# Hybrid mLSTM and retention mixer with convolutional gated FFN and norms

A Trainium2 kernel in Tile, and a series of changes to it. Each change is traced through the code, then its result is given.

The kernel normalises a 1040-token residual held in SBUF, runs eight heads (four mLSTM, four retention) chunk by chunk, and adds each head's output projection into `resid`. TensorE mostly multiplies fp32 values split into `hi` and `lo` parts; ScalarE and VectorE empty PSUM and GpSimd helps with the splits. Weights are loaded and split by an ordered list of `units`, which `need` issues a few entries ahead of use. The FFN runs eleven block pairs, each with seven products over plain and combined half-sequence blocks for up and gate, a three-tap convolution, Silu, the gate multiply and a down projection into `resid`. Order between engines comes from dependencies tracked on tiles, and pool tags bound how many tiles live at once.

## The inputs

The reference program's inputs, by name, type and shape:

~~~text
x: float32 [1, 1024, 1024]
meta_tokens: float32 [16, 1024]
norm_mix_g: float32 [1, 1024]
w_in: float32 [1, 1024, 6152]
ml_conv_w: float32 [1, 4, 1024]
ml_b_i: float32 [1, 4]
ml_b_f: float32 [1, 4]
ml_norm_g: float32 [1, 1024]
rt_norm_g: float32 [1, 1024]
w_out: float32 [1, 2048, 1024]
norm_ffn_g: float32 [1, 1024]
w_up: float32 [1, 1024, 2816]
w_gate: float32 [1, 1024, 2816]
ffn_conv_w: float32 [1, 3, 2816]
w_down: float32 [1, 2816, 1024]
norm_final_g: float32 [1024]
~~~

## The kernel

This version passes the check below.

~~~python
import math
from contextlib import ExitStack
import numpy as np
import concourse.bass as bass
import concourse.tile as tile
from concourse import mybir
from concourse._compat import with_exitstack
F32 = mybir.dt.float32
F32R = mybir.dt.float32r
AF = mybir.ActivationFunctionType
ALU = mybir.AluOpType
PS = bass.MemoryType.PSUM
DR = bass.MemoryType.DRAM
P = 128
D = 1024
KB = D // P
META = 16
SEQ = 1024
T = META + SEQ
KEEP = 14
H = 4
DV = 256
FF = 2816
NFB = FF // P
NPAIR = NFB // 2
HB = 4 * P
XW = SEQ // 2 + 2
EPS = 1e-6
NEG = -1e30
KSCALE = 128.0 ** -0.5
UN = 4 * 264
CH = [(0, META)] + [(META + i * P, P) for i in range(SEQ // P)]
NCH = len(CH)
R36 = NCH * H
PIECES = [(0, 400, (0, 1, 2, 3)), (400, 784, (4, 5, 6)), (784, 1040, (7, 8))]
WMAX = 400
def piece_of(c):
    for i, (_, _, cs) in enumerate(PIECES):
        if c in cs:
            return i
def log_gamma():
    return np.log1p(-np.exp2(-(5.0 + np.arange(H, dtype=np.float64))))
V_MIX, V_FFN, V_FIN, V_MLG, V_RTG, V_CONV, V_FCONV, V_BI, V_BF = 0, 8, 16, 24, 32, 40, 72, 138, 139
V_N = 140
C_ID, C_M01, C_GV, C_GV0, C_EPS = 0, 128, 256, 260, 264
C_N = 268
@with_exitstack
def body(ctx, tc, h_in, vecs, cst, mask_in, rot, w_v0, w_v, w_fm, w_out, w_up, w_gate, w_down, out):
    nc = tc.nc
    lg = log_gamma()
    per = ctx.enter_context(tc.tile_pool(name="per", bufs=1))
    wraw = ctx.enter_context(tc.tile_pool(name="wraw", bufs=2))
    wsp = ctx.enter_context(tc.tile_pool(name="wsp", bufs=3))
    tmp = ctx.enter_context(tc.tile_pool(name="tmp", bufs=2))
    spare = {}
    def spare_tile(kind, name):
        if isinstance(spare[kind], list):
            spare[kind].append(spare[kind].pop(0))
            return spare[kind][-1]
        pool, tag, bufs, n = spare[kind]
        return pool.tile([P, n], F32, tag=tag, name=name, bufs=bufs)
    ps = ctx.enter_context(tc.tile_pool(name="ps", bufs=1, space=PS))
    dram = ctx.enter_context(tc.tile_pool(name="dram", bufs=1, space=DR))
    vec = per.tile([P, V_N], F32, name="vec")
    cs = per.tile([P, C_N], F32, name="cs")
    resid = per.tile([P, KB, T], F32, name="resid")
    uhf = per.tile([P, KB * T], F32R, name="uhf")
    ulf = per.tile([P, KB * T], F32R, name="ulf")
    uh, ul = (x.rearrange("p (k t) -> p k t", k=KB) for x in (uhf, ulf))
    mixed = ExitStack()
    mxp = mixed.enter_context(tc.tile_pool(name="mxp", bufs=1, side="right"))
    mh = mxp.tile([P, 2, T - KEEP], F32R, name="mh")
    ml = mxp.tile([P, 2, T - KEEP], F32R, name="ml")
    epsc = per.tile([P, 1], F32, name="epsc")
    Rb = per.tile([P, T], F32, name="Rb")
    ident = cs[:, C_ID:C_ID + P]
    NP = [(0, 144), (144, 400), (400, 784), (784, 1040)]
    nc.sync.dma_start(resid[:, :, 0:144], h_in[:, :, 0:144])
    nc.sync.dma_start(vec, vecs)
    nc.vector.memset(epsc, EPS)
    nc.scalar.activation(Rb[:, 0:1], epsc, AF.Square)
    PSB = {"pp": 3, "sA": 2, "num": 1, "upd": 1, "tr": 1}
    def pp(name, tag="pp"):
        return ps.tile([P, 512], F32, tag=tag, name=name, bufs=PSB[tag])
    units = []
    ready = {}
    issued = [0]
    def unit(key, src, n, eng="pool"):
        units.append((key, src, n, eng))
    def raw_tile(nm):
        return wraw.tile([P, UN], F32, tag="raw", name="raw_" + nm)
    def split_tiles(nm):
        return [wsp.tile([P, UN], F32R, tag=t, name=f"{t}_{nm}") for t in ("hi", "lo")]
    def issue(upto):
        while issued[0] < min(upto, len(units)):
            u = units[issued[0]]
            issued[0] += 1
            if callable(u[1]):
                ready[u[0]] = u[1]()
                continue
            key, src, n, eng = u
            nm = "_".join(str(k) for k in key)
            raw = raw_tile(nm)
            sub = 4 if key[:2] == ("v", 0) else 1
            cuts = [n * i // sub for i in range(sub + 1)]
            for c0, c1 in zip(cuts, cuts[1:]):
                nc.sync.dma_start(raw[:, c0:c1], src[:, c0:c1])
            hi, lo = split_tiles(nm)
            for i, (c0, c1) in enumerate(zip(cuts, cuts[1:])):
                e = nc.vector if eng == "dve" and i % 2 == 0 else nc.gpsimd
                nc.scalar.copy(hi[:, c0:c1], raw[:, c0:c1])
                e.tensor_tensor(lo[:, c0:c1], raw[:, c0:c1], hi[:, c0:c1].bitcast(F32), ALU.subtract)
            ready[key] = (hi, lo, raw)
    order = {}
    def need(key, ahead):
        if not order:
            order.update({u[0]: i for i, u in enumerate(units)})
        issue(order[key] + 1 + ahead)
        return ready[key]
    def u_v(h):
        for half in range(2):
            if h == 0:
                unit(("v", 0, half), w_v0[half], 4 * 264, eng="dve")
            else:
                unit(("v", h, half), w_v[h - 1, half], 4 * 256, eng="dve" if half else "pool")
    def u_f(h, kind, eng="pool"):
        j = {"q": 0, "k": 1, "o": 2}[kind]
        for b in range(2 if kind == "o" else 1):
            unit((kind, h, b), w_fm[h, j + b], D, eng=eng)
    def u_wo(h):
        for j in range(2):
            unit(("w", h, j), w_out[h, j], D)
    u_v(0)
    u_f(0, "q")
    u_f(0, "k")
    for h in range(8):
        u_f(h, "o")
        if h:
            u_wo(h - 1)
        if h < 7:
            u_v(h + 1)
            u_f(h + 1, "q")
            u_f(h + 1, "k")
    u_wo(7)
    fpool = []
    fraws = {}
    fseq = [(kind, i) for i in range(NPAIR) for kind in ("up", "ga", "dn")]
    fsrc = {"up": w_up, "ga": w_gate, "dn": w_down}
    def fetch(u):
        if u >= len(fseq) or u in fraws:
            return
        kind, i = fseq[u]
        r = []
        for j in range(2):
            nm = f"{kind}{i}_{j}"
            t = raw_tile(nm) if u % 2 == 0 else fpool[0].tile([P, 2 * HB], F32, tag="fraw", name="fraw_" + nm, bufs=2)
            nc.sync.dma_start(t[:, :2 * HB], fsrc[kind][i, j])
            r.append((t[:, :HB], t[:, HB:2 * HB], t[:, :2 * HB]))
        fraws[u] = r
    def fsplit(nm, srcs):
        hi, lo = split_tiles(nm)
        o = 0
        for x in srcs:
            n = x.shape[1]
            nc.scalar.copy(hi[:, o:o + n], x)
            nc.gpsimd.tensor_tensor(lo[:, o:o + n], x, hi[:, o:o + n].bitcast(F32), ALU.subtract)
            o += n
        return hi, lo
    def fstep(u, s):
        kind, i = fseq[u]
        nm = f"{kind}{i}_{s}"
        fetch(u)
        (a11, a12, r0), (a21, a22, r1) = fraws[u]
        if s:
            fetch(u + 1)
        if kind == "dn":
            return fsplit(nm, [(r0, r1)[s]])
        if s == 0:
            return fsplit(nm, [r0])
        if s == 1:
            s1 = fpool[0].tile([P, HB], F32, tag="s1", name="s1_" + nm, bufs=1)
            fraws[u, "s1"] = s1
            nc.vector.tensor_tensor(s1, a21, a22, ALU.add)
            nc.vector.tensor_tensor(a21, a21, a11, ALU.subtract)
            nc.vector.tensor_tensor(a11, a11, s1, ALU.subtract)
            return fsplit(nm, [a11, a21])
        if s == 2:
            return fsplit(nm, [a22, fraws[u, "s1"]])
        nc.vector.tensor_tensor(a12, a12, a11, ALU.add)
        return fsplit(nm, [a12])
    for u, (kind, i) in enumerate(fseq):
        for s in range(2 if kind == "dn" else 4):
            units.append(((kind, i, s), lambda u=u, s=s: fstep(u, s)))
    def gained(kb, t0, t1, gcol, dve=False):
        g = vec[:, gcol + kb:gcol + kb + 1]
        if dve:
            nc.vector.tensor_scalar(uh[:, kb, t0:t1], resid[:, kb, t0:t1], g, None, ALU.mult)
        else:
            nc.scalar.activation(uh[:, kb, t0:t1], resid[:, kb, t0:t1], AF.Copy, scale=g)
        nc.vector.scalar_tensor_tensor(ul[:, kb, t0:t1], resid[:, kb, t0:t1], g, uh[:, kb, t0:t1].bitcast(F32), ALU.mult, ALU.subtract)
    def squares(ss, kb, t0, t1, nm, eng=None):
        n = t1 - t0
        dst = ss if kb == 0 else spare_tile("sq", f"sq{nm}_{kb}")
        nc.scalar.activation(dst[:, :n], resid[:, kb, t0:t1], AF.Square)
        if kb:
            (eng or nc.vector).tensor_tensor(ss[:, :n], ss[:, :n], dst[:, :n], ALU.add)
    def squares2(ss, t0, t1, nm):
        n = t1 - t0
        sq = [None] * KB
        for kb in (0, 4, 1, 5, 2, 6, 3, 7):
            sq[kb] = ss if kb == 0 else spare_tile("sq", f"sq{nm}_{kb}")
            nc.scalar.activation(sq[kb][:, :n], resid[:, kb, t0:t1], AF.Square)
            if kb % 4:
                e, b = (nc.vector, ss) if kb < 4 else (nc.gpsimd, sq[4])
                e.tensor_tensor(b[:, :n], b[:, :n], sq[kb][:, :n], ALU.add)
        nc.vector.tensor_tensor(ss[:, :n], ss[:, :n], sq[4][:, :n], ALU.add)
    def sumsq(nm):
        return spare_tile("ss", "ss" + nm)
    def rms(ss, t0, t1, nm, col, rb, ptags=("tr", "num")):
        n = t1 - t0
        subs = []
        o = 0
        if t0 < META:
            subs.append((0, META - t0))
            o = META - t0
        while o < n:
            subs.append((o, min(P, n - o)))
            o += P
        ns = len(subs)
        pc = ps.tile([P, 512], F32, tag=ptags[0], name="pc" + nm)
        for i, (o, w) in enumerate(subs):
            nc.tensor.matmul(pc[:w, i:i + 1], ss[:, o:o + w], cs[:, C_M01 + P - 1:C_M01 + P], start=True, stop=True)
        i0 = 1 if subs[0][1] < P else 0
        if i0:
            w = subs[0][1]
            nc.scalar.activation(col[:w, 0:1], pc[:w, 0:1], AF.Sqrt, bias=epsc[:w], scale=1.0 / D)
            nc.vector.reciprocal(col[:w, 0:1], col[:w, 0:1])
        nc.scalar.activation(col[:, i0:ns], pc[:, i0:ns], AF.Sqrt, bias=epsc, scale=1.0 / D)
        nc.vector.reciprocal(col[:, i0:ns], col[:, i0:ns])
        pr = ps.tile([P, 512], F32, tag=ptags[1], name="pr" + nm)
        for i, (o, w) in enumerate(subs):
            nc.tensor.matmul(pr[:, o:o + w], col[:w, i:i + 1].to_broadcast([w, P]), ident[:w, :w], start=True, stop=True)
        nc.scalar.copy(rb, pr[:, :n])
    mix = ExitStack()
    st = mix.enter_context(tc.tile_pool(name="st", bufs=1))
    wk = mix.enter_context(tc.tile_pool(name="wk", bufs=2))
    cols = st.tile([P, 3, R36], F32, name="cols")
    dec = st.tile([P, R36], F32, name="dec")
    sig = st.tile([P, 2, T - KEEP], F32, name="sig")
    gts = st.tile([P, 2, NCH, H], F32, name="gts")
    nc.gpsimd.memset(gts[:, :, 0, :], 0.0)
    scr = dram.tile([2, R36, P], F32, name="scr")
    Rc = st.tile([P, NCH], F32, name="Rc")
    Rg = st.tile([P, H, NCH], F32, name="Rg")
    ug = st.tile([P, KB, 32], F32, name="ug")
    mask = st.tile([P, P], F32, name="mask")
    A1 = st.tile([P, T], F32, name="A1")
    A2 = st.tile([P, T], F32, name="A2")
    qT = st.tile([P, T], F32, name="qT")
    kT = st.tile([P, T], F32, name="kT")
    vh = st.tile([P, NCH, DV + 2], F32R, name="vh")
    vl = st.tile([P, NCH, DV + 2], F32R, name="vl")
    nc.gpsimd.memset(vh[:, 0, :].bitcast(F32), 0.0)
    nc.gpsimd.memset(vl[:, 0, :].bitcast(F32), 0.0)
    nc.gpsimd.memset(vh[:, :, DV:].bitcast(F32), 0.0)
    nc.gpsimd.memset(vl[:, :, DV:].bitcast(F32), 0.0)
    nc.gpsimd.memset(vh[:, :, DV:DV + 1].bitcast(F32), 1.0)
    def v_evac(h, c, L, src):
        r = Rc[:L, c:c + 1] if h < H else Rg[:L, h - H, c:c + 1]
        nc.scalar.activation(vh[:L, c, :DV], src[:L, :DV], AF.Copy, scale=r)
        nc.vector.scalar_tensor_tensor(vl[:L, c, :DV], src[:L, :DV], r, vh[:L, c, :DV].bitcast(F32), ALU.mult, ALU.subtract)
        if h == 0:
            nc.vector.tensor_scalar(gts[:L, :, c, :], src[:L, DV:DV + 8].rearrange("p (a b) -> p a b", a=2), Rc[:L, c:c + 1], None, ALU.mult)
    def v_group(h, c, tag="pp"):
        t0, L = CH[c]
        nv = 264 if h == 0 else 256
        U = [need(("v", h, i), 2 - i) for i in range(2)]
        pv = pp(f"pv{h}_{c}", tag)
        if c == 0:
            for i in range(2):
                for j in range(4):
                    nc.tensor.matmul(pv[32 * j:32 * j + 32, :nv], ug[:, 4 * i + j, :], U[i][2][:, j * nv:(j + 1) * nv],
                                     start=i == 0, stop=i == 1, tile_position=(0, 32 * j))
            t = wk.tile([P, WMAX], F32, tag="cv", name=f"v0_{h}", bufs=2)[:META]
            nc.scalar.copy(t[:, :nv], pv[:META, :nv])
            for j in range(1, 4):
                nc.vector.tensor_tensor(t[:, :nv], pv[32 * j:32 * j + META, :nv], t[:, :nv], ALU.add)
            return lambda: v_evac(h, 0, META, t)
        for kb in range(KB):
            hi, lo, _ = U[kb // 4]
            o = (kb % 4) * nv
            a, b = uh[:, kb, t0:t0 + L], ul[:, kb, t0:t0 + L]
            nc.tensor.matmul(pv[:L, :nv], a, hi[:, o:o + nv], start=kb == 0, stop=False)
            nc.tensor.matmul(pv[:L, :nv], a, lo[:, o:o + nv], start=False, stop=False)
            nc.tensor.matmul(pv[:L, :nv], b, hi[:, o:o + nv], start=False, stop=kb == KB - 1)
        return lambda: v_evac(h, c, L, pv)
    def fm_mms(pt, U, t0, t1):
        hi, lo, _ = U
        n = t1 - t0
        for kb in range(KB):
            a, b = hi[:, kb * P:(kb + 1) * P], lo[:, kb * P:(kb + 1) * P]
            nc.tensor.matmul(pt[:, :n], a, uh[:, kb, t0:t1], start=kb == 0, stop=False)
            nc.tensor.matmul(pt[:, :n], a, ul[:, kb, t0:t1], start=False, stop=False)
            nc.tensor.matmul(pt[:, :n], b, uh[:, kb, t0:t1], start=False, stop=kb == KB - 1)
    halo = {}
    def qk_group(h, kind, p):
        t0, t1, _ = PIECES[p]
        n = t1 - t0
        U = need((kind, h, 0), 2)
        pt = pp(f"p{kind}{h}_{p}")
        fm_mms(pt, U, t0, t1)
        dst = (qT if kind == "q" else kT)[:, t0:t1]
        raw = wk.tile([P, WMAX + 4], F32, tag="rawp", name=f"r{kind}{h}_{p}", bufs=2)
        if h < H:
            if p == 0:
                nc.gpsimd.memset(raw[:, :3], 0.0)
            else:
                pr, pn = halo[kind]
                nc.gpsimd.tensor_copy(raw[:, :3], pr[:, pn:pn + 3])
            halo[kind] = (raw, n)
            nc.vector.tensor_tensor(raw[:, 3:3 + n], pt[:, :n], Rb[:, t0:t1], ALU.mult)
            w = V_CONV + ((0 if kind == "q" else H) + h) * 4
            cv = wk.tile([P, WMAX], F32, tag="cv", name=f"cv{kind}{h}_{p}", bufs=2)
            nc.vector.tensor_scalar(cv[:, :n], raw[:, 3:3 + n], vec[:, w + 3:w + 4], None, ALU.mult)
            for j in (2, 1, 0):
                nc.vector.scalar_tensor_tensor(cv[:, :n], raw[:, j:j + n], vec[:, w + j:w + j + 1], cv[:, :n], ALU.mult, ALU.add)
            nc.scalar.activation(dst, cv[:, :n], AF.Silu)
        else:
            nc.vector.tensor_tensor(raw[:, :n], pt[:, :n], Rb[:, t0:t1], ALU.mult)
            sw = wk.tile([P, WMAX], F32, tag="cv", name=f"sw{kind}{h}_{p}", bufs=2)
            nc.vector.tensor_tensor(dst, raw[:, :n], A1[:, t0:t1], ALU.mult)
            nc.vector.tensor_tensor(sw[0:64, :n], raw[64:128, :n], A2[64:128, t0:t1], ALU.mult)
            nc.gpsimd.tensor_tensor(sw[64:128, :n], raw[0:64, :n], A2[0:64, t0:t1], ALU.mult)
            nc.vector.tensor_tensor(dst, dst, sw[:, :n], ALU.add)
    def o_group(h, b, p):
        t0, t1, _ = PIECES[p]
        t0 = max(t0, KEEP)
        n = t1 - t0
        U = need(("o", h, b), 2)
        pt = pp(f"po{h}_{b}_{p}")
        fm_mms(pt, U, t0, t1)
        s = sig[:, b, t0 - KEEP:t1 - KEEP]
        nc.vector.tensor_tensor(s, pt[:, :n], Rb[:, t0:t1], ALU.mult)
        nc.scalar.activation(s, s, AF.Sigmoid if h < H else AF.Silu)
    wtags = ("pp", "sA", "pp", "num", "pp", "sA", "upd")
    def wo_group(h, mb, p):
        t0, t1, _ = PIECES[p]
        t0 = max(t0, KEEP)
        n = t1 - t0
        s = slice(t0 - KEEP, t1 - KEEP)
        hi, lo, _ = need(("w", h, mb // 4), 1)
        pt = pp(f"pw{h}_{mb}_{p}", wtags[(p * 8 + mb) % 7] if h == 7 and p else "pp")
        for kt in range(2):
            o = (kt * 4 + mb % 4) * P
            a, b = hi[:, o:o + P], lo[:, o:o + P]
            nc.tensor.matmul(pt[:, :n], a, mh[:, kt, s], start=kt == 0, stop=False)
            nc.tensor.matmul(pt[:, :n], a, ml[:, kt, s], start=False, stop=False)
            nc.tensor.matmul(pt[:, :n], b, mh[:, kt, s], start=False, stop=kt == 1)
        nc.vector.tensor_tensor(resid[:, mb, t0:t1], pt[:, :n], resid[:, mb, t0:t1], ALU.add)
    def gates():
        nrow = [0]
        nsm = [0]
        def row(nm):
            i = nrow[0]
            nrow[0] += 1
            return (A1, A2)[i // 8][:R36, (i % 8) * P:(i % 8 + 1) * P]
        def small(p, n):
            i = nsm[0]
            nsm[0] += n
            return A2[:p, 6 * P + i:6 * P + i + n]
        pg = ps.tile([P, 512], F32, tag="sA", name="pg", bufs=2)
        nc.tensor.transpose(pg[:R36, 0:P], gts[:, 0].rearrange("p a b -> p (a b)"), ident)
        nc.tensor.transpose(pg[:R36, P:2 * P], gts[:, 1].rearrange("p a b -> p (a b)"), ident)
        li, x, ax, w, lf = row("li"), row("x"), row("ax"), row("w"), row("lf")
        bi = small(R36, 1)
        nc.vector.tensor_scalar(bi, vec[:R36, V_BI:V_BI + 1], 1.0 / 15.0, None, ALU.mult)
        nc.scalar.activation(li, pg[:R36, 0:P], AF.Tanh, bias=bi, scale=1.0 / 15.0)
        nc.vector.tensor_scalar(li, li, 15.0, None, ALU.mult)
        nc.vector.memset(li[0:H, META:], NEG)
        nc.vector.tensor_scalar(x, pg[:R36, P:2 * P], vec[:R36, V_BF:V_BF + 1], None, ALU.add)
        nc.vector.tensor_scalar(ax, x, -1.0, None, ALU.mult)
        nc.vector.tensor_tensor(ax, ax, x, ALU.min)
        nc.scalar.activation(ax, ax, AF.Exp)
        nc.vector.tensor_scalar(w, ax, 1.0, None, ALU.add)
        nc.scalar.activation(lf, w, AF.Ln)
        nc.vector.tensor_scalar(w, w, -1.0, None, ALU.add)
        nc.vector.tensor_tensor(ax, ax, w, ALU.subtract)
        nc.vector.tensor_tensor(lf, lf, ax, ALU.add)
        nc.vector.tensor_scalar(x, x, 0.0, None, ALU.min)
        nc.vector.tensor_tensor(lf, x, lf, ALU.subtract)
        nc.vector.memset(lf[0:H, META:], 0.0)
        b, t, cm, z, one = row("b"), row("t"), row("cm"), row("z"), row("one")
        nc.vector.memset(z, 0.0)
        nc.vector.memset(one, 1.0)
        nc.vector.tensor_tensor_scan(b, one, lf, 0.0, ALU.mult, ALU.add)
        nc.vector.tensor_tensor(t, li, b, ALU.subtract)
        nc.vector.tensor_tensor_scan(cm, z, t, -3e38, ALU.add, ALU.max)
        ce = small(R36, 1)
        nc.vector.tensor_tensor(ce, b[:, P - 1:P], cm[:, P - 1:P], ALU.add)
        pe = ps.tile([P, 512], F32, tag="sA", name="pe", bufs=2)
        nc.tensor.transpose(pe[0:1, 0:R36], b[:, P - 1:P], ident[:R36, :R36])
        nc.tensor.transpose(pe[0:1, 64:64 + R36], ce, ident[:R36, :R36])
        be = small(1, R36)
        am = small(1, R36)
        mr = small(1, R36 + H)
        nc.vector.tensor_copy(be, pe[0:1, 0:R36])
        nc.vector.tensor_copy(am, pe[0:1, 64:64 + R36])
        nc.vector.memset(mr[:, 0:H], NEG)
        for h in range(H):
            nc.vector.tensor_tensor_scan(
                mr[:, H:].rearrange("p (c h) -> p h c", h=H)[:, h], be.rearrange("p (c h) -> p h c", h=H)[:, h],
                am.rearrange("p (c h) -> p h c", h=H)[:, h], NEG, ALU.add, ALU.max)
        em = small(1, R36)
        dr = small(1, R36)
        nc.vector.tensor_tensor(em, be, mr[:, H:], ALU.subtract)
        nc.vector.tensor_tensor(dr, em, mr[:, 0:R36], ALU.add)
        nc.scalar.activation(dr, dr, AF.Exp)
        pf = ps.tile([P, 512], F32, tag="sA", name="pf", bufs=2)
        nc.tensor.matmul(pf[:, 0:R36], cs[0:1, C_M01:C_M01 + P], dr, start=True, stop=True)
        nc.tensor.matmul(pf[:R36, 64:65], mr[:, 0:R36], cs[0:1, C_M01:C_M01 + 1], start=True, stop=True)
        nc.tensor.matmul(pf[:R36, 65:66], em, cs[0:1, C_M01:C_M01 + 1], start=True, stop=True)
        mc = small(R36, 2)
        nc.vector.tensor_copy(dec, pf[:, 0:R36])
        nc.vector.tensor_copy(mc, pf[:R36, 64:66])
        nc.vector.tensor_scalar(mc[:, 1:2], mc[:, 1:2], math.log(KSCALE), None, ALU.add)
        e, wi, ws = row("e"), row("wi"), row("ws")
        nc.vector.tensor_scalar(e, cm, mc[:, 0:1], -1.0, ALU.max, ALU.mult)
        nc.sync.dma_start(scr[0], e)
        nc.scalar.activation(wi, e, AF.Exp, bias=mc[:, 0:1])
        nc.sync.dma_start(scr[1], wi)
        nc.scalar.activation(ws, t, AF.Exp, bias=mc[:, 1:2])
        nc.vector.tensor_tensor(b, e, b, ALU.subtract)
        nc.scalar.activation(b, b, AF.Exp, scale=2.0)
        nc.vector.tensor_scalar(t, t, math.log(KSCALE), None, ALU.add)
        pt = ps.tile([P, 512], F32, tag="sA", name="pt", bufs=2)
        for i, r in enumerate((t, ws, b)):
            nc.tensor.transpose(pt[:, i * 64:i * 64 + R36], r, ident[:R36, :R36])
        nc.vector.tensor_copy(cols, pt[:, 0:192].rearrange("p (a b) -> p a b", b=64)[:, :, :R36])
    def tables(h):
        if h > H:
            return
        if h == H:
            nc.sync.dma_start(A1, rot[:, 0])
            nc.sync.dma_start(A2, rot[:, 1])
            return
        src = scr.rearrange("x (c h) t -> x h c t", h=H)
        for x, a in ((0, A1), (1, A2)):
            if x == 0:
                nc.sync.dma_start(a[:, :META], src[x, h, 0, :META].partition_broadcast(P))
            nc.sync.dma_start(a[:, META:].rearrange("p (c t) -> p c t", t=P), src[x, h, 1:].partition_broadcast(P))
        m = mask
        a = A1[:, META:].rearrange("p (c t) -> p c t", t=P)
        nc.gpsimd.tensor_tensor(A1[:, :META], A1[:, :META], m[:, :META], ALU.add)
        nc.gpsimd.tensor_tensor(a, a, m.rearrange("p (o t) -> p o t", o=1).to_broadcast([P, NCH - 1, P]), ALU.add)
        for c in range(NCH):
            t0, L = CH[c]
            nc.scalar.activation(A1[:, t0:t0 + L], A1[:, t0:t0 + L], AF.Exp, bias=cols[:, 0, c * H + h:c * H + h + 1])
    pre = {}
    state = {}
    outs = {}
    def split(src, n, nm, tag, eng):
        nb = 1 if tag == "S" else 2
        hi = wk.tile([P, n], F32R, tag=tag + "h", name=f"{nm}h", bufs=nb)
        lo = wk.tile([P, n], F32R, tag=tag + "l", name=f"{nm}l", bufs=nb)
        nc.scalar.copy(hi, src)
        eng.tensor_tensor(lo, src, hi.bitcast(F32), ALU.subtract)
        return hi, lo
    def scan_a(h, c):
        t0, L = CH[c]
        q, k = qT[:, t0:t0 + L], kT[:, t0:t0 + P]
        s = ps.tile([P, 512], F32, tag="sA", name=f"s{h}_{c}", bufs=2)
        nc.tensor.matmul(s[:, :L], k, q, start=True, stop=True)
        ptf = wk.tile([P, P], F32, tag="pt", name=f"pt{h}_{c}", bufs=2)
        last = c == NCH - 1
        kw = qd = None
        if not last:
            nc.tensor.transpose(s[:, P:2 * P], k, ident)
            kh = wk.tile([P, P], F32R, tag="kwh", name=f"kwh{h}_{c}", bufs=2)
            kl = wk.tile([P, P], F32R, tag="kwl", name=f"kwl{h}_{c}", bufs=2)
            kw = (kh, kl)
        if h < H:
            nc.vector.tensor_tensor(ptf[:, :L], s[:, :L], A1[:, t0:t0 + L], ALU.mult)
            if not last:
                w = cols[:, 1, c * H + h:c * H + h + 1]
                nc.scalar.activation(kh, s[:, P:2 * P], AF.Copy, scale=w)
                nc.vector.scalar_tensor_tensor(kl, s[:, P:2 * P], w, kh.bitcast(F32), ALU.mult, ALU.subtract)
            if c:
                qf = wk.tile([P, P], F32, tag="qd", name=f"qd{h}_{c}", bufs=1)
                nc.gpsimd.tensor_tensor(qf, q, A2[:, t0:t0 + L], ALU.mult)
                qd = split(qf, P, f"qd{h}_{c}", "qd", nc.gpsimd)
        else:
            nc.vector.scalar_tensor_tensor(ptf[:, :L], s[:, :L], float(np.exp(-lg[h - H] * L)), cs[:, C_M01:C_M01 + L], ALU.mult, ALU.mult)
            if not last:
                nc.scalar.copy(kh, s[:, P:2 * P])
                nc.vector.tensor_tensor(kl, s[:, P:2 * P], kh.bitcast(F32), ALU.subtract)
            if c:
                qd = split(q, P, f"qd{h}_{c}", "qd", nc.gpsimd)
        pt = split(ptf[:, :L], L, f"pt{h}_{c}", "pt", nc.gpsimd)
        pre[c] = (pt, kw, qd)
    def mm3(out, a, b, start, stop):
        nc.tensor.matmul(out, a[0], b[0], start=start, stop=False)
        nc.tensor.matmul(out, a[0], b[1], start=False, stop=False)
        nc.tensor.matmul(out, a[1], b[0], start=False, stop=stop)
    def scan_b(h, c):
        L = CH[c][1]
        p = piece_of(c)
        slot = PIECES[p][2].index(c)
        nv = DV + 2 if h < H else DV
        pt, kw, qd = pre.pop(c)
        v = (vh[:, c, :nv], vl[:, c, :nv])
        if slot == 0:
            num = wk.tile([P, 4, DV + 2], F32, tag="num", name=f"num{h}_{p}", bufs=1)
            mv = wk.tile([P, 4, 2], F32, tag="mv", name=f"mv{h}_{p}", bufs=2)
            outs[p] = (num, mv)
            if p == 0:
                nc.gpsimd.memset(mv[:, 0, :], 1.0)
                if h < H:
                    nc.gpsimd.memset(num[:, 0, DV:DV + 1], 1.0)
        num, mv = outs[p]
        if c < NCH - 1:
            up = ps.tile([P, 512], F32, tag="upd", name=f"u{h}_{c}")
            mm3(up[:, :nv], kw, v, True, True)
        pn = ps.tile([P, 512], F32, tag="num", name=f"n{h}_{c}")
        mm3(pn[:L, :nv], pt, v, True, c == 0)
        if c:
            mm3(pn[:L, :nv], qd, tuple(x[:, :nv] for x in state["S"]), False, True)
        nd = DV + 1 if h < H else DV
        nc.scalar.copy(num[:L, slot, :nd], pn[:L, :nd])
        if c < NCH - 1:
            C = wk.tile([P, DV + 2], F32, tag="C", name=f"C{h}_{c}", bufs=2)
            if c == 0:
                nc.vector.tensor_copy(C[:, :nv], up[:, :nv])
            else:
                r = c * H + h
                d = dec[:, r:r + 1] if h < H else float(np.exp(lg[h - H] * P))
                nc.vector.scalar_tensor_tensor(C[:, :nv], state["C"][:, :nv], d, up[:, :nv], ALU.mult, ALU.add)
            state["C"] = C
            state["S"] = split(C[:, :nv], nv, f"S{h}_{c}", "S", nc.vector)
        sb = wk.tile([P, 6], F32, tag="bn", name=f"bn{h}_{c}", bufs=2)
        nc.vector.bn_stats(sb[:L], num[:L, slot, :DV])
        nc.vector.bn_aggr(mv[:L, slot, :], sb[:L])
    def post_steps(h, p):
        t0, t1, chs = PIECES[p]
        n = len(chs)
        m = {}
        def stats():
            num, mv = outs.pop(p)
            z = wk.tile([P, 4], F32, tag="z", name=f"z{h}_{p}", bufs=2)
            if h < H:
                den = num[:, 0:n, DV]
                e2 = cols[:, 2].rearrange("p (c h) -> p h c", h=H)[:, h, chs[0]:chs[0] + n]
                nc.vector.tensor_tensor(z[:, :n], den, den, ALU.mult)
                nc.vector.tensor_tensor(z[:, :n], z[:, :n], e2, ALU.max)
                nc.vector.scalar_tensor_tensor(z[:, :n], z[:, :n], EPS, mv[:, 0:n, 1], ALU.mult, ALU.add)
                nc.scalar.activation(z[:, :n], z[:, :n], AF.Sqrt)
            else:
                nc.scalar.activation(z[:, :n], mv[:, 0:n, 1], AF.Sqrt, bias=cs[:, C_EPS + h - H:C_EPS + h - H + 1])
            nc.vector.reciprocal(z[:, :n], z[:, :n])
            for i, c in enumerate(chs):
                L = CH[c][1]
                nc.vector.tensor_scalar(num[:L, i, :DV], num[:L, i, :DV], mv[:L, i, 0:1], z[:L, i:i + 1], ALU.subtract, ALU.mult)
            m["num"] = num
        def half(b):
            num = m["num"]
            tr = ps.tile([P, 512], F32, tag="tr", name=f"tr{h}_{p}_{b}")
            for i, c in enumerate(chs):
                c0, L = CH[c]
                nc.tensor.transpose(tr[:, c0 - t0:c0 - t0 + L], num[:L, i, b * P:(b + 1) * P], ident[:L, :L])
            a0 = max(t0, KEEP)
            w = t1 - a0
            s = slice(a0 - KEEP, t1 - KEEP)
            mx = wk.tile([P, WMAX], F32, tag="mx", name=f"mx{h}_{p}_{b}", bufs=2)
            g = (V_MLG if h < H else V_RTG) + (h % H) * 2 + b
            nc.vector.scalar_tensor_tensor(mx[:, :w], tr[:, a0 - t0:t1 - t0], vec[:, g:g + 1], sig[:, b, s], ALU.mult, ALU.mult)
            nc.scalar.copy(mh[:, b, s], mx[:, :w])
            nc.vector.tensor_tensor(ml[:, b, s], mx[:, :w], mh[:, b, s].bitcast(F32), ALU.subtract)
        return [stats, lambda: half(0), lambda: half(1)]
    def ab(h, c):
        def f():
            if c + 1 < NCH:
                scan_a(h, c + 1)
            scan_b(h, c)
        return f
    def merge(main, side, start=0, stop=None):
        stop = len(main) if stop is None else stop
        done = 0
        for i, m in enumerate(main):
            m()
            if i + 1 > start:
                want = len(side) * min(i + 1 - start, stop - start) // (stop - start)
                while done < want:
                    side[done]()
                    done += 1
        while done < len(side):
            side[done]()
            done += 1
    spare["sq"] = [t[:, o:o + WMAX] for t in (qT, kT, sig[:, 0], sig[:, 1]) for o in (0, WMAX)]
    spare["ss"] = (wk, "mx", 2, WMAX)
    issue(2)
    nc.sync.dma_start(cs, cst)
    nc.sync.dma_start(mask, mask_in)
    for t0, t1 in NP[1:]:
        nc.sync.dma_start(resid[:, :, t0:t1], h_in[:, :, t0:t1])
    tags = {1: "pp", 0: "pp", 2: "pp", 3: "sA", 4: "sA", 5: "num", 6: "upd", 7: "pp", 8: "pp"}
    chunks = [(1, 0), (2, 3), (4, 5, 6), (7, 8)]
    evacs = []
    def first_norm(i):
        t0, t1 = NP[i]
        ss = sumsq(f"a{t0}")
        squares2(ss, t0, t1, f"a{t0}")
        rms(ss, t0, t1, f"a{t0}", Rc[:, min(chunks[i]):max(chunks[i]) + 1], Rb[:, t0:t1], ptags=("tr", "tr"))
        for f in evacs[i]:
            f()
    for i, (t0, t1) in enumerate(NP):
        for kb in range(KB):
            gained(kb, t0, t1, V_MIX, dve=i == 0 or kb % 4 == 0)
        if i == 0:
            nc.vector.tensor_tensor(ug, resid[:, :, :32], vec[:, V_MIX:V_MIX + KB].rearrange("p (k o) -> p k o", o=1).to_broadcast([P, KB, 32]), ALU.mult)
        evacs.append([v_group(0, c, tags[c]) for c in chunks[i]])
        if i:
            first_norm(i - 1)
    first_norm(3)
    for h in range(H):
        nc.gpsimd.tensor_tensor(Rg[:META, h, 0:1], Rc[:META, 0:1], cs[:META, C_GV0 + h:C_GV0 + h + 1], ALU.mult)
        nc.gpsimd.tensor_scalar(Rg[:, h, 1:], Rc[:, 1:], cs[:, C_GV + h:C_GV + h + 1], None, ALU.mult)
    for kind in "qk":
        for p in range(3):
            qk_group(0, kind, p)
            if kind == "q" and p == 0:
                gates()
    tables(0)
    for h in range(8):
        A = lambda c, h=h: (lambda: scan_a(h, c))
        B = lambda c, h=h: ab(h, c)
        merge([lambda b=b, p=p: o_group(h, b, p) for b in range(2) for p in range(3)], [A(0), B(0), B(1), B(2), B(3)])
        side = [[], post_steps(h, 0) + [B(4), B(5)], [B(6)] + post_steps(h, 1) + [B(7)]]
        if h:
            for p in range(3):
                merge([lambda mb=mb: wo_group(h - 1, mb, p) for mb in range(8)], side[p])
            side = []
        else:
            side = side[0] + side[1] + side[2]
        side += [B(8)] + post_steps(h, 2)
        if h < 7:
            merge([lambda c=c: v_group(h + 1, c)() for c in range(NCH)], side)
            tables(h + 1)
            for kind in "qk":
                for p in range(3):
                    qk_group(h + 1, kind, p)
    TA, TB = KEEP, KEEP + XW - 2
    blocks = {}
    def xb(i):
        return blocks[i]
    for i in range(4):
        blocks[i] = tuple(x[:, i * 4 * XW:(i + 1) * 4 * XW].rearrange("p (k j) -> p k j", k=4) for x in (uhf, ulf))
    def xput(i, k, j0, j1, src, g=None, hi_eng=None, lo_eng=None):
        hi, lo = (x[:, k, j0:j1] for x in xb(i))
        if g is None:
            (hi_eng or nc.scalar.copy)(hi, src)
            (lo_eng or nc.gpsimd).tensor_tensor(lo, src, hi.bitcast(F32), ALU.subtract)
        else:
            nc.scalar.activation(hi, src, AF.Copy, scale=g)
            nc.vector.scalar_tensor_tensor(lo, src, g, hi.bitcast(F32), ALU.mult, ALU.subtract)
    def xsingle(kb, t0, t1):
        xput(kb // 4, kb % 4, t0 - TA, t1 - TA, resid[:, kb, t0:t1], vec[:, V_FFN + kb:V_FFN + kb + 1])
    def ftile(nm):
        return fp.tile([P, XW + 2], F32, tag="f", name=nm, bufs=5)
    def xcomb(k, j0, j1):
        n = j1 - j0
        g1, g4 = (vec[:, V_FFN + kb:V_FFN + kb + 1] for kb in (k, k + 4))
        A1_, A4, B1, B4 = (resid[:, kb, o + j0:o + j1] for o in (TA, TB) for kb in (k, k + 4))
        d, t = (ftile(f"x{x}{k}_{j0}") for x in "dt")
        t3 = ftile(f"xe{k}_{j0}")
        H2 = XW // 2 + 2
        d, u4 = d[:, :n], d[:, H2 - 1:H2 - 1 + n]
        t2, t4 = t[:, :n], t[:, H2 - 1:H2 - 1 + n]
        t3 = t3[:, :n]
        nc.vector.tensor_tensor(d, B1, A1_, ALU.subtract)
        nc.scalar.activation(u4, B4, AF.Copy, scale=g4)
        nc.vector.scalar_tensor_tensor(t2, d, g1, u4, ALU.mult, ALU.subtract)
        nc.vector.scalar_tensor_tensor(t3, B1, g1, u4, ALU.mult, ALU.subtract)
        nc.vector.scalar_tensor_tensor(t4, A4, g4, t2, ALU.mult, ALU.add)
        xput(4, k, j0, j1, t2)
        xput(5, k, j0, j1, t3)
        xput(6, k, j0, j1, t4)
        xput(3, k, j0, j1, d, g1)
        xput(2, k, j0, j1, u4)
    FTAGS = ("pp", "sA", "pp", "num", "pp", "sA", "upd", "tr")
    fctr = [0]
    def fps(nm):
        fctr[0] += 1
        return pp(nm, FTAGS[fctr[0] % 8])
    def second_norm(p):
        t0, t1, _ = PIECES[p]
        t0 = max(t0, KEEP)
        ss = Rb[:, t0:t1]
        for kb in range(KB):
            squares(ss, kb, t0, t1, f"b{p}")
        rms(ss, t0, t1, f"b{p}", tmp.tile([P, 4], F32, tag="rcol", name=f"rcolb{p}"), Rb[:, t0:t1], ptags=("tr", "tr"))
    def last_wo(p, mb):
        t0, t1, _ = PIECES[p]
        wo_group(7, mb, p)
        if t0 < TA + XW:
            xsingle(mb, max(t0, KEEP), min(t1, TA + XW))
        if p and mb >= 4:
            if p == 1:
                xcomb(mb - 4, 0, PIECES[1][1] - TB)
            else:
                xcomb(mb - 4, PIECES[1][1] - TB, XW)
    pairs = (0, 4, 1, 5, 2, 6, 3, 7)
    merge([lambda mb=mb: last_wo(0, mb) for mb in pairs], side)
    mix.close()
    fp = ctx.enter_context(tc.tile_pool(name="fp", bufs=2))
    fpool.append(fp)
    spare["sq"] = (fp, "f", 5, XW + 2)
    xh = fp.tile([P, 3, 4, XW], F32R, name="xh", bufs=1)
    xl = fp.tile([P, 3, 4, XW], F32R, name="xl", bufs=1)
    for i in range(3):
        blocks[4 + i] = (xh[:, i], xl[:, i])
    for p in (1, 2):
        for mb in pairs:
            last_wo(p, mb)
        second_norm(p - 1)
    second_norm(2)
    mixed.close()
    fp2 = ctx.enter_context(tc.tile_pool(name="fp2", bufs=1, side="right"))
    ahs = fp2.tile([P, 2, SEQ], F32R, name="ahs")
    cvs = {}
    als = {}
    PROD = ((0, 0, 0), (0, 1, 1), (1, 0, 4), (1, 1, 5), (2, 0, 6), (2, 1, 3), (3, 0, 2))
    HALF = SEQ // 2
    def act_lo(m, half):
        return als[m, half]
    def act_hi(m, half):
        return ahs[:, m, half * HALF:(half + 1) * HALF]
    def seven(kind, i, chunks, done):
        r = {}
        later = []
        for n, (s, o, x) in enumerate(PROD):
            hi, lo = need((kind, i, s), 2)
            xs = xb(x)
            if n == 0:
                r["s"] = ftile(f"s{kind}{i}")
            elif n == 1:
                r["c"] = ftile(f"c{kind}{i}")
            elif n == 3:
                r["t"] = ftile(f"t{kind}{i}")
            elif n == 4:
                r["d"] = ftile(f"d{kind}{i}")
            w = 0
            for ci, (j0, j1) in enumerate(chunks):
                L = j1 - j0
                pt = fps(f"p{kind}{i}_{n}_{ci}")
                for k in range(4):
                    a, b = (v[:, o * HB + k * P:o * HB + (k + 1) * P] for v in (hi, lo))
                    nc.tensor.matmul(pt[:, :L], a, xs[0][:, k, j0:j1], start=k == 0, stop=False)
                    nc.tensor.matmul(pt[:, :L], a, xs[1][:, k, j0:j1], start=False, stop=False)
                    nc.tensor.matmul(pt[:, :L], b, xs[0][:, k, j0:j1], start=False, stop=k == 3)
                S, C, T_, D_ = (r[q][:, w:w + L] if q in r else None for q in "sctd")
                add = lambda out, x: nc.vector.tensor_tensor(out, pt[:, :L], x, ALU.add)
                if n == 0:
                    nc.scalar.copy(S, pt[:, :L])
                elif n == 1:
                    add(C, S)
                elif n == 2:
                    add(S, S)
                elif n == 3:
                    add(T_, S)
                elif n == 4:
                    add(D_, T_)
                elif n == 5:
                    add(T_, T_)
                    add(S, S)
                else:
                    add(S, S)
                w += L
            for f in later:
                f()
            later = []
            if n == 1:
                later += done(0, 0, r["c"], False)
            elif n == 4:
                later += done(1, 0, r["d"], False)
            elif n == 5:
                later += done(1, 1, r["t"], False)
            elif n == 6:
                for f in done(0, 1, r["s"], True):
                    f()
    def up_part(i):
        def done(m, half, c, last):
            t0 = (TA, TB)[half]
            w = V_FCONV + (2 * i + m) * 3
            (nc.vector if last else nc.gpsimd).tensor_tensor(c[:, :XW], c[:, :XW], Rb[:, t0:t0 + XW], ALU.mult)
            def conv():
                cv = cvs[m, half] = fp2.tile([P, HALF], F32, tag="cv", name=f"cv{i}_{m}{half}", bufs=5)
                nc.vector.tensor_scalar(cv, c[:, 2:XW], vec[:, w + 2:w + 3], None, ALU.mult)
                for j in (1, 0):
                    nc.vector.scalar_tensor_tensor(cv, c[:, j:j + HALF], vec[:, w + j:w + j + 1], cv, ALU.mult, ALU.add)
                nc.scalar.activation(cv, cv, AF.Silu)
                nc.gpsimd.tensor_tensor(cv, cv, Rb[:, t0 + 2:t0 + XW], ALU.mult)
            return [conv]
        seven("up", i, [(0, 258), (258, XW)], done)
    def gate_part(i):
        def done(m, half, c, last):
            cv = cvs[m, half]
            al = als[m, half] = fp2.tile([P, HALF], F32R, tag="cv", name=f"al{i}_{m}{half}", bufs=5)
            ah = act_hi(m, half)
            nc.vector.tensor_tensor(cv, cv, c[:, :HALF], ALU.mult)
            nc.scalar.copy(ah, cv)
            nc.vector.tensor_tensor(al, cv, ah.bitcast(F32), ALU.subtract)
            return []
        seven("ga", i, [(2, XW)], done)
    def down_group(i, mb, t0, t1):
        n = t1 - t0
        hi, lo = need(("dn", i, mb // 4), 1 if mb < 4 else 2)
        half = (t0 - META) // HALF
        s = slice(t0 - META - half * HALF, t1 - META - half * HALF)
        pt = fps(f"pd{i}_{mb}_{t0}")
        for b in range(2):
            ah, al = act_hi(b, half)[:, s], act_lo(b, half)[:, s]
            o = b * HB + mb % 4 * P
            w0, w1 = hi[:, o:o + P], lo[:, o:o + P]
            nc.tensor.matmul(pt[:, :n], w0, ah, start=b == 0, stop=False)
            nc.tensor.matmul(pt[:, :n], w0, al, start=False, stop=False)
            nc.tensor.matmul(pt[:, :n], w1, ah, start=False, stop=b == 1)
        nc.vector.tensor_tensor(resid[:, mb, t0:t1], pt[:, :n], resid[:, mb, t0:t1], ALU.add)
    for i in range(NPAIR):
        up_part(i)
        gate_part(i)
        if i < NPAIR - 1:
            for j in range(2):
                for half in range(2):
                    for mb in range(4 * j, 4 * j + 4):
                        down_group(i, mb, META + half * HALF, META + (half + 1) * HALF)
    OP = [(META, META + HALF), (META + HALF, 784), (784, T)]
    def final_rms(p):
        a0, t1 = OP[p]
        rms(Rb[:, a0:t1], a0, t1, f"c{p}", tmp.tile([P, 4], F32, tag="rcol", name=f"rcolc{p}"), Rb[:, a0:t1], ptags=("tr", "upd"))
    def final_out(p, pool, cuts):
        a0, t1 = OP[p]
        R = Rb[:, a0:t1]
        for c0, c1 in zip(cuts, cuts[1:]):
            for mb in range(c0, c1):
                g = vec[:, V_FIN + mb:V_FIN + mb + 1]
                x = resid[:, mb, a0:t1]
                if mb in pool:
                    nc.scalar.activation(x, x, AF.Copy, scale=g)
                    nc.gpsimd.tensor_tensor(x, x, R, ALU.mult)
                else:
                    nc.vector.scalar_tensor_tensor(x, x, g, R, ALU.mult, ALU.mult)
            nc.sync.dma_start(out[:, c0:c1, a0 - META:t1 - META], resid[:, c0:c1, a0:t1])
    def last_down(p):
        a0, t1 = OP[p]
        for mb in range(8):
            down_group(NPAIR - 1, mb, a0, t1)
            squares(Rb[:, a0:t1], mb, a0, t1, f"c{p}")
    last_down(0)
    last_down(1)
    final_rms(0)
    final_out(0, (1, 3, 5, 7), (0, 4, 8))
    final_rms(1)
    last_down(2)
    final_rms(2)
    final_out(1, (1, 3, 5, 7), (0, 4, 8))
    final_out(2, (2, 5, 7), (0, 3, 6, 8))
_OUT = (P, KB, SEQ)
def _lay(inputs):
    f = lambda n: np.asarray(inputs[n])
    x, meta = f("x"), f("meta_tokens")
    a = {}
    hT = np.concatenate([meta, x[0]], axis=0).T
    a["h_in"] = hT.reshape(KB, P, T).transpose(1, 0, 2)
    def colv(v):
        return v.reshape(-1, P).T
    vecs = np.zeros((P, V_N), np.float32)
    vecs[:, V_MIX:V_MIX + 8] = colv(f("norm_mix_g")[0])
    vecs[:, V_FFN:V_FFN + 8] = colv(f("norm_ffn_g")[0])
    vecs[:, V_FIN:V_FIN + 8] = colv(f("norm_final_g"))
    vecs[:, V_MLG:V_MLG + 8] = colv(f("ml_norm_g")[0])
    vecs[:, V_RTG:V_RTG + 8] = colv(f("rt_norm_g")[0])
    vecs[:, V_CONV:V_CONV + 32] = f("ml_conv_w")[0].reshape(4, 8, P).transpose(2, 1, 0).reshape(P, 32)
    vecs[:, V_FCONV:V_FCONV + 66] = f("ffn_conv_w")[0].reshape(3, NFB, P).transpose(2, 1, 0).reshape(P, 66)
    vecs[:R36, V_BI] = np.tile(f("ml_b_i")[0], NCH)
    vecs[:R36, V_BF] = np.tile(f("ml_b_f")[0], NCH)
    a["vecs"] = vecs
    lg = log_gamma()
    cst = np.zeros((P, C_N), np.float64)
    cst[:, C_ID:C_ID + P] = np.eye(P)
    i = np.arange(P)
    a["mask_in"] = np.where(i[None, :] >= i[:, None], 0.0, NEG).astype(np.float32)
    cst[:, C_M01:C_M01 + P] = i[None, :] >= i[:, None]
    for h in range(H):
        m = i[:META]
        cst[:, C_GV + h] = np.exp(lg[h] * (P - 1 - i)) * KSCALE
        cst[:META, C_GV0 + h] = np.exp(lg[h] * (META - 1 - m)) * KSCALE
        cst[:, C_EPS + h] = EPS * np.exp(-2.0 * lg[h] * (i + 1))
    a["cst"] = cst.astype(np.float32)
    inv = np.float32(10000.0) ** (-np.arange(0, P, 2, dtype=np.float32) / np.float32(P))
    pos = np.arange(T, dtype=np.float32) + np.float32(64 - META)
    ang = (pos[None, :] * inv.astype(np.float32)[:, None]).astype(np.float32)
    c, s = np.cos(ang), np.sin(ang)
    a["rot"] = np.stack([np.concatenate([c, c], 0), np.concatenate([s, -s], 0)], 1).astype(np.float32)
    w = f("w_in")[0].reshape(KB, P, -1)
    mq, mk, mvv, mo, mi, mf, rq, rk, rv, rg = 0, 512, 1024, 2048, 3072, 3076, 3080, 3592, 4104, 5128
    wv0 = np.concatenate([w[:, :, mvv:mvv + DV], w[:, :, mi:mi + H], w[:, :, mf:mf + H]], axis=2)
    a["w_v0"] = wv0.reshape(2, 4, P, 264).transpose(0, 2, 1, 3).reshape(2, P, 4 * 264)
    vs = [w[:, :, mvv + h * DV:mvv + (h + 1) * DV] for h in range(1, H)] + [w[:, :, rv + h * DV:rv + (h + 1) * DV] for h in range(H)]
    a["w_v"] = np.stack([v.reshape(2, 4, P, DV).transpose(0, 2, 1, 3).reshape(2, P, 4 * DV) for v in vs])
    def blk(o):
        return w[:, :, o:o + P].transpose(1, 0, 2).reshape(P, D)
    fm = []
    for h in range(8):
        q, k, o = (mq, mk, mo) if h < H else (rq, rk, rg)
        g = h % H
        fm.append(np.stack([blk(q + g * P), blk(k + g * P), blk(o + g * DV), blk(o + g * DV + P)]))
    a["w_fm"] = np.stack(fm)
    a["w_out"] = f("w_out")[0].reshape(8, 2, P, 2, 4, P).transpose(0, 3, 2, 1, 4, 5).reshape(8, 2, P, D)
    for n in ("w_up", "w_gate"):
        a[n] = f(n)[0].reshape(2, 4, P, NPAIR, 2, P).transpose(3, 4, 2, 0, 1, 5).reshape(NPAIR, 2, P, D)
    a["w_down"] = f("w_down")[0].reshape(NPAIR, 2, P, 2, HB).transpose(0, 3, 2, 1, 4).reshape(NPAIR, 2, P, D)
    return {k: np.ascontiguousarray(v) for k, v in a.items()}
def kernel(**inputs):
    import concourse.bacc as bacc
    from concourse.bass_utils import run_bass_kernel_spmd
    nc = bacc.Bacc("TRN2", target_bir_lowering=False, num_devices=1, dynamic_dma_scratch_size=1024)
    arrays, args = {}, []
    for name, arr in _lay(inputs).items():
        arrays[name + "_d"] = arr
        args.append((name, nc.dram_tensor(name + "_d", arr.shape, mybir.dt.from_np(arr.dtype), kind="ExternalInput").ap()))
    o = nc.dram_tensor("out_d", _OUT, F32, kind="ExternalOutput").ap()
    with tile.TileContext(nc, schedule_with_timeline_sim=True) as tc:
        body(tc, out=o, **dict(args))
    r = run_bass_kernel_spmd(nc, [arrays], core_ids=[0])
    got = r.results[0]["out_d"]
    return np.ascontiguousarray(got.transpose(2, 1, 0).reshape(1, SEQ, D))
~~~

## The check

Each version is built for the chip and then run in the instruction-level simulator with its race detector on. The run must end, and the outputs must be finite and agree with the reference within bounds. A version can fail by a data race (a PSUM bank conflict among them), a semaphore race, a deadlock, NaN or inf, wrong values, a read of memory that it has not written, or a refusal by the build. The simulator fills memory that was never written with NaN and refuses most reads of bytes that still belong to an earlier tile. Tile gives a tile its slot at its first write; tiles of one tag take their slots in the order in which the code first writes them, while other ready work may be reordered; a deadlock over slots is found when the kernel is built.

## Change 1, to the kernel above

~~~diff
--- before.py
+++ after.py
@@ -653,38 +653,40 @@
         return blocks[i]
     for i in range(4):
         blocks[i] = tuple(x[:, i * 4 * XW:(i + 1) * 4 * XW].rearrange("p (k j) -> p k j", k=4) for x in (uhf, ulf))
-    def xput(i, k, j0, j1, src, g=None, hi_eng=None, lo_eng=None):
+    def xput(i, k, j0, j1, src, lo_eng=None):
         hi, lo = (x[:, k, j0:j1] for x in xb(i))
-        if g is None:
-            (hi_eng or nc.scalar.copy)(hi, src)
-            (lo_eng or nc.gpsimd).tensor_tensor(lo, src, hi.bitcast(F32), ALU.subtract)
-        else:
-            nc.scalar.activation(hi, src, AF.Copy, scale=g)
-            nc.vector.scalar_tensor_tensor(lo, src, g, hi.bitcast(F32), ALU.mult, ALU.subtract)
-    def xsingle(kb, t0, t1):
-        xput(kb // 4, kb % 4, t0 - TA, t1 - TA, resid[:, kb, t0:t1], vec[:, V_FFN + kb:V_FFN + kb + 1])
+        nc.scalar.copy(hi, src)
+        (lo_eng or nc.gpsimd).tensor_tensor(lo, src, hi.bitcast(F32), ALU.subtract)
     def ftile(nm):
         return fp.tile([P, XW + 2], F32, tag="f", name=nm, bufs=5)
+    H2 = XW // 2 + 2
+    def normed(dst, kb, t0, n):
+        nc.vector.scalar_tensor_tensor(dst, resid[:, kb, t0:t0 + n], vec[:, V_FFN + kb:V_FFN + kb + 1], Rb[:, t0:t0 + n], ALU.mult, ALU.mult)
+    def xfirst(k, j0, j1):
+        n = j1 - j0
+        f = ftile(f"xa{k}_{j0}")
+        for i, o in ((0, 0), (1, H2 - 1)):
+            u = f[:, o:o + n]
+            normed(u, k + 4 * i, TA + j0, n)
+            xput(i, k, j0, j1, u, nc.vector)
     def xcomb(k, j0, j1):
         n = j1 - j0
-        g1, g4 = (vec[:, V_FFN + kb:V_FFN + kb + 1] for kb in (k, k + 4))
-        A1_, A4, B1, B4 = (resid[:, kb, o + j0:o + j1] for o in (TA, TB) for kb in (k, k + 4))
-        d, t = (ftile(f"x{x}{k}_{j0}") for x in "dt")
-        t3 = ftile(f"xe{k}_{j0}")
-        H2 = XW // 2 + 2
-        d, u4 = d[:, :n], d[:, H2 - 1:H2 - 1 + n]
-        t2, t4 = t[:, :n], t[:, H2 - 1:H2 - 1 + n]
-        t3 = t3[:, :n]
-        nc.vector.tensor_tensor(d, B1, A1_, ALU.subtract)
-        nc.scalar.activation(u4, B4, AF.Copy, scale=g4)
-        nc.vector.scalar_tensor_tensor(t2, d, g1, u4, ALU.mult, ALU.subtract)
-        nc.vector.scalar_tensor_tensor(t3, B1, g1, u4, ALU.mult, ALU.subtract)
-        nc.vector.scalar_tensor_tensor(t4, A4, g4, t2, ALU.mult, ALU.add)
+        fa, fb, fc = (ftile(f"x{x}{k}_{j0}") for x in "abc")
+        a1, a4, b1, b4 = (f[:, o:o + n] for f in (fa, fb) for o in (0, H2 - 1))
+        t2 = fc[:, :n]
+        normed(b1, k, TB + j0, n)
+        normed(a1, k, TA + j0, n)
+        normed(b4, k + 4, TB + j0, n)
+        normed(a4, k + 4, TA + j0, n)
+        nc.vector.tensor_tensor(a1, b1, a1, ALU.subtract)
+        nc.vector.tensor_tensor(t2, a1, b4, ALU.subtract)
+        nc.vector.tensor_tensor(b1, b1, b4, ALU.subtract)
+        nc.vector.tensor_tensor(a4, a4, t2, ALU.add)
         xput(4, k, j0, j1, t2)
-        xput(5, k, j0, j1, t3)
-        xput(6, k, j0, j1, t4)
-        xput(3, k, j0, j1, d, g1)
-        xput(2, k, j0, j1, u4)
+        xput(5, k, j0, j1, b1)
+        xput(6, k, j0, j1, a4)
+        xput(3, k, j0, j1, a1, nc.vector)
+        xput(2, k, j0, j1, b4)
     FTAGS = ("pp", "sA", "pp", "num", "pp", "sA", "upd", "tr")
     fctr = [0]
     def fps(nm):
@@ -697,18 +699,9 @@
         for kb in range(KB):
             squares(ss, kb, t0, t1, f"b{p}")
         rms(ss, t0, t1, f"b{p}", tmp.tile([P, 4], F32, tag="rcol", name=f"rcolb{p}"), Rb[:, t0:t1], ptags=("tr", "tr"))
-    def last_wo(p, mb):
-        t0, t1, _ = PIECES[p]
-        wo_group(7, mb, p)
-        if t0 < TA + XW:
-            xsingle(mb, max(t0, KEEP), min(t1, TA + XW))
-        if p and mb >= 4:
-            if p == 1:
-                xcomb(mb - 4, 0, PIECES[1][1] - TB)
-            else:
-                xcomb(mb - 4, PIECES[1][1] - TB, XW)
+    JM = PIECES[1][1] - TB
     pairs = (0, 4, 1, 5, 2, 6, 3, 7)
-    merge([lambda mb=mb: last_wo(0, mb) for mb in pairs], side)
+    merge([lambda mb=mb: wo_group(7, mb, 0) for mb in pairs], side)
     mix.close()
     fp = ctx.enter_context(tc.tile_pool(name="fp", bufs=2))
     fpool.append(fp)
@@ -717,11 +710,20 @@
     xl = fp.tile([P, 3, 4, XW], F32R, name="xl", bufs=1)
     for i in range(3):
         blocks[4 + i] = (xh[:, i], xl[:, i])
-    for p in (1, 2):
-        for mb in pairs:
-            last_wo(p, mb)
-        second_norm(p - 1)
+    for mb in pairs:
+        wo_group(7, mb, 1)
+    second_norm(0)
+    second_norm(1)
+    for mb in pairs:
+        wo_group(7, mb, 2)
+    for k in range(4):
+        xfirst(k, 0, JM)
+        xfirst(k, JM, XW)
+    for k in range(4):
+        xcomb(k, 0, JM)
     second_norm(2)
+    for k in range(4):
+        xcomb(k, JM, XW)
     mixed.close()
     fp2 = ctx.enter_context(tc.tile_pool(name="fp2", bufs=1, side="right"))
     ahs = fp2.tile([P, 2, SEQ], F32R, name="ahs")
@@ -788,16 +790,13 @@
                     f()
     def up_part(i):
         def done(m, half, c, last):
-            t0 = (TA, TB)[half]
             w = V_FCONV + (2 * i + m) * 3
-            (nc.vector if last else nc.gpsimd).tensor_tensor(c[:, :XW], c[:, :XW], Rb[:, t0:t0 + XW], ALU.mult)
             def conv():
                 cv = cvs[m, half] = fp2.tile([P, HALF], F32, tag="cv", name=f"cv{i}_{m}{half}", bufs=5)
                 nc.vector.tensor_scalar(cv, c[:, 2:XW], vec[:, w + 2:w + 3], None, ALU.mult)
                 for j in (1, 0):
                     nc.vector.scalar_tensor_tensor(cv, c[:, j:j + HALF], vec[:, w + j:w + j + 1], cv, ALU.mult, ALU.add)
                 nc.scalar.activation(cv, cv, AF.Silu)
-                nc.gpsimd.tensor_tensor(cv, cv, Rb[:, t0 + 2:t0 + XW], ALU.mult)
             return [conv]
         seven("up", i, [(0, 258), (258, XW)], done)
     def gate_part(i):
~~~

The change scales the residual by the norm gain and Rb before the FFN blocks are split, in new xfirst and xcomb steps, and drops both Rb multiplies from up_part. Two things are to be checked: whether second_norm has written every column of Rb that normed reads, and whether the up and gate products each carry the Rb factor exactly once.

`second_norm(p)` writes `Rb` over `PIECES[p]` cut at `KEEP`: columns 14 to 399, 400 to 783 and 784 to 1039. `JM` is 784 - 526 = 258. `xfirst` reads 14 to 527, and `xcomb(k, 0, JM)` reads 14 to 271 and 526 to 783; both stand after `second_norm(0)` and `second_norm(1)`. `xcomb(k, JM, XW)` reads 272 to 527 and 784 to 1039 and stands after `second_norm(2)`. The matching `wo_group(7, mb, p)` additions to `resid` also come earlier, so every read has a tracked earlier writer.

`normed` multiplies by the gain and by `Rb` once. After it, `xcomb` only adds and subtracts: b1 - a1, that minus b4, b1 - b4, and a4 plus the second. These are the same combinations for blocks 2 to 6. At offsets 0 and 258 with n at most 258, two slices fit a 516-column `f` tile without overlap.

The same blocks feed `seven("up", ...)` and `seven("ga", ...)`, which are linear. With both later `Rb` multiplies removed, up and gate each carry one factor.

Verdict: it passes the check.

Result: the version passed the check.

## Change 2, to the kernel above

~~~diff
--- before.py
+++ after.py
@@ -166,6 +166,14 @@
             nc.gpsimd.tensor_tensor(lo[:, o:o + n], x, hi[:, o:o + n].bitcast(F32), ALU.subtract)
             o += n
         return hi, lo
+    def fsums(u):
+        if (u, "s1") in fraws:
+            return
+        (a11, a12, _), (a21, a22, _) = fraws[u]
+        s1 = fraws[u, "s1"] = fpool[0].tile([P, HB], F32, tag="s1", name=f"s1_{u}", bufs=1)
+        nc.vector.tensor_tensor(s1, a21, a22, ALU.add)
+        nc.vector.tensor_tensor(a21, a21, a11, ALU.subtract)
+        nc.vector.tensor_tensor(a11, a11, s1, ALU.subtract)
     def fstep(u, s):
         kind, i = fseq[u]
         nm = f"{kind}{i}_{s}"
@@ -188,9 +196,10 @@
             return fsplit(nm, [a22, fraws[u, "s1"]])
         nc.vector.tensor_tensor(a12, a12, a11, ALU.add)
         return fsplit(nm, [a12])
-    for u, (kind, i) in enumerate(fseq):
-        for s in range(2 if kind == "dn" else 4):
-            units.append(((kind, i, s), lambda u=u, s=s: fstep(u, s)))
+    fu = [(u, s) for u, (kind, _) in enumerate(fseq) for s in range(2 if kind == "dn" else 4)]
+    fu.insert(1, fu.pop(4))
+    for u, s in fu:
+        units.append((fseq[u] + (s,), lambda u=u, s=s: fstep(u, s)))
     def gained(kb, t0, t1, gcol, dve=False):
         g = vec[:, gcol + kb:gcol + kb + 1]
         if dve:
@@ -712,21 +721,22 @@
     mix.close()
     fp = ctx.enter_context(tc.tile_pool(name="fp", bufs=2))
     fpool.append(fp)
-    spare["sq"] = (fp, "f", 5, XW + 2)
     xh = fp.tile([P, 3, 4, XW], F32R, name="xh", bufs=1)
     xl = fp.tile([P, 3, 4, XW], F32R, name="xl", bufs=1)
     for i in range(3):
         blocks[4 + i] = (xh[:, i], xl[:, i])
+    need(("up", 0, 0), 0)
+    fetch(1)
+    fsums(0)
     for p in (1, 2):
         for mb in pairs:
             last_wo(p, mb)
-        second_norm(p - 1)
-    second_norm(2)
     mixed.close()
     fp2 = ctx.enter_context(tc.tile_pool(name="fp2", bufs=1, side="right"))
     ahs = fp2.tile([P, 2, SEQ], F32R, name="ahs")
     cvs = {}
     als = {}
+    spare["sq"] = (fp2, "cv", 5, SEQ // 2)
     PROD = ((0, 0, 0), (0, 1, 1), (1, 0, 4), (1, 1, 5), (2, 0, 6), (2, 1, 3), (3, 0, 2))
     HALF = SEQ // 2
     def act_lo(m, half):
@@ -790,8 +800,13 @@
         def done(m, half, c, last):
             t0 = (TA, TB)[half]
             w = V_FCONV + (2 * i + m) * 3
-            (nc.vector if last else nc.gpsimd).tensor_tensor(c[:, :XW], c[:, :XW], Rb[:, t0:t0 + XW], ALU.mult)
+            scale = lambda: (nc.vector if last else nc.gpsimd).tensor_tensor(c[:, :XW], c[:, :XW], Rb[:, t0:t0 + XW], ALU.mult)
+            first = i == 0 and m + half == 0
+            if not first:
+                scale()
             def conv():
+                if first:
+                    scale()
                 cv = cvs[m, half] = fp2.tile([P, HALF], F32, tag="cv", name=f"cv{i}_{m}{half}", bufs=5)
                 nc.vector.tensor_scalar(cv, c[:, 2:XW], vec[:, w + 2:w + 3], None, ALU.mult)
                 for j in (1, 0):
~~~

The change reorders the first weight units, prepares the first pair early with fsums, drops the second_norm calls, moves the sq tag to fp2 and defers one scale into conv. Two things are to be checked: whether Rb holds the FFN norm's factors when up_part reads it, and whether a11, a21 and s1 are combined exactly once across fsums(0) and fstep(0, 1).

`first_norm` fills all of `Rb`, columns 0 to 1039, with factors computed from the loaded residual. The diff removes both calls of `second_norm`, and the next writer is `squares(Rb[:, a0:t1], ...)` in `last_down(0)`, after `up_part(10)`. Meanwhile eight heads of `wo_group` have changed `resid`. The scaling of `c` and the multiply of `cv` therefore apply stale mixing-norm factors in all eleven pairs. Deferring one scale does no harm, since `scale()` still precedes the taps.

`fsums(0)` sets s1 = a21 + a22, then a21 -= a11, then a11 -= s1. `fstep(0, 1)` never tests `fraws[u, "s1"]` and does all three again. From original a11, a21, a22 = a, c, d it leaves s1 = c - a + d, a21 = 2c - 2a + d and a11 = 2(a - c - d). This second fault spoils steps 1 to 3 of `up` pair 0.

The first finished `c` uses only products 0 and 1, whose weights `fstep(0, 0)` split beforehand. It meets the stale `Rb` first. Both errors pass through `down_group` into `out`.

Verdict: it gives wrong values.

Result: the version gave wrong values.

~~~text
output 0 (1, 1024, 1024): relative error 4.769e-01 (under 2e-2 is asked for); farthest at (0, 806, 726): -44.16082763671875 for 20.942378997802734
~~~

## Change 3, to the kernel above

~~~diff
--- before.py
+++ after.py
@@ -797,7 +797,6 @@
                 for j in (1, 0):
                     nc.vector.scalar_tensor_tensor(cv, c[:, j:j + HALF], vec[:, w + j:w + j + 1], cv, ALU.mult, ALU.add)
                 nc.scalar.activation(cv, cv, AF.Silu)
-                nc.gpsimd.tensor_tensor(cv, cv, Rb[:, t0 + 2:t0 + XW], ALU.mult)
             return [conv]
         seven("up", i, [(0, 258), (258, XW)], done)
     def gate_part(i):
~~~

The change removes the multiply of cv by Rb that followed the Silu in conv of up_part. Two things are to be checked: whether gate_part's multiply into cv waits for the Silu that is now its last writer, and whether the gate projection receives its Rb factor exactly once on the way to ahs and al.

After the removal, `nc.scalar.activation(cv, cv, AF.Silu)` is the last writer of `cvs[m, half]` in `up_part`. `gate_part(i)` follows `up_part(i)` in the code and runs `nc.vector.tensor_tensor(cv, cv, c[:, :HALF], ALU.mult)` on the same tile. That is a tracked read after write between ScalarE and VectorE, so the multiply waits for Silu.

The blocks are filled by `xsingle` and `xcomb` from `resid` and the `V_FFN` gains only; `Rb` is not in them. For up, `done` multiplies `c` by `Rb[:, t0:t0 + XW]` once. For gate, `seven("ga", ...)` delivers a product of unnormalised input, and `gate_part` has no `Rb` operand. The deleted line, over `Rb[:, t0 + 2:t0 + XW]`, was the only place where the 512 gate columns of a half received their factor.

So `ahs` and `al` hold each column divided by its own `Rb`. `down_group` adds that to a `resid` that is not scaled likewise, in eleven pairs. The final norm cannot cancel a factor carried by only one addend, and `out` is wrong.

Verdict: it gives wrong values.

Result: the version gave wrong values.

~~~text
output 0 (1, 1024, 1024): relative error 3.747e-01 (under 2e-2 is asked for); farthest at (0, 838, 620): 15.595135688781738 for -30.78635025024414
~~~
